# A change to a kernel

A Trainium2 kernel in raw Bass. Each change is traced through the code before it is run; then its result is given, and at the end why.

## The inputs

From the reference program:

~~~python
D_MODEL = 2048
BATCH = 1
SEQ = 256
DEPTH = 1
N_MIXERS = 4
GROUP_WIDTH = D_MODEL // N_MIXERS
GDN_HEADS = 4
GDN_HEAD_DIM = GROUP_WIDTH // GDN_HEADS
MLSTM_HEADS = 4
MLSTM_HEAD_DIM = GROUP_WIDTH // MLSTM_HEADS
RGLRU_BLOCKS = 4
RGLRU_BLOCK_DIM = GROUP_WIDTH // RGLRU_BLOCKS
RGLRU_C = 8.0
RWKV_HEAD_DIM = 64
RWKV_HEADS = GROUP_WIDTH // RWKV_HEAD_DIM
RWKV_DECAY_LORA = 64
RWKV_A_LORA = 64
RWKV_GATE_LORA = 128
CONV_WIDTH = 4
CHUNK = 64
FFN_HIDDEN = -(-8 * D_MODEL // (3 * 256)) * 256
NORM_EPS = 1e-6
RWKV_LN_EPS = 64e-5
GDN_COLS = 4 * GROUP_WIDTH + 2 * GDN_HEADS
MLSTM_COLS = 4 * GROUP_WIDTH + 2 * MLSTM_HEADS
RGLRU_COLS = 2 * GROUP_WIDTH
RWKV_COLS = 3 * GROUP_WIDTH + RWKV_DECAY_LORA + RWKV_A_LORA + RWKV_GATE_LORA
IN_COLS = GDN_COLS + MLSTM_COLS + RGLRU_COLS + RWKV_COLS
MIXER_SPLITS = [GDN_COLS, GDN_COLS + MLSTM_COLS, GDN_COLS + MLSTM_COLS + RGLRU_COLS]
_first_inputs = first_inputs
_narrow_inputs = first_inputs
MEM_LEN = 256
def setup_inputs(seed=0):
    out = dict(first_inputs(seed))
    for name, value in second_inputs(seed + 1).items():
        if name != "x":
            out[name + "_2"] = value
    return out
def setup_inputs(seed=0):
    import zlib
    import numpy as np
    out = dict(_drawn_inputs(seed))
    spreads = {}
    factors = {'mem_2': 8.0,
     'norm_in_g_2': 8.0,
     'norm_mem_g_2': 8.0,
     'w_in_2': 8.0,
     'w_mem_kv_2': 8.0,
     'w_proj_a_2': 8.0,
     'w_proj_b_2': 8.0,
     'w_proj_m_2': 8.0,
     'w_out_2': 8.0}
    for name, (base, spread) in spreads.items():
        noise = np.random.default_rng([zlib.crc32(name.encode()), seed]).standard_normal(out[name].shape)
        drawn = base * np.exp(spread * noise) if base else spread * noise
        out[name] = __import__('jax').numpy.asarray(drawn.astype(out[name].dtype))
    for name, factor in factors.items():
        out[name] = (out[name] * factor).astype(out[name].dtype)
    return out
~~~

## The kernel

This version passes the check below. Parts that the changes do not touch are left out, as marked.

~~~python
from collections import namedtuple
from contextlib import ExitStack
from functools import partial
import numpy as np
import concourse.bass as bass
from concourse import mybir
ALU = mybir.AluOpType
ACT = mybir.ActivationFunctionType
F32 = mybir.dt.float32
F32R = mybir.dt.float32r
AX_X = mybir.AxisListType.X
MUL, ADD, SUB, MAX, MIN, BYP = ALU.mult, ALU.add, ALU.subtract, ALU.max, ALU.min, ALU.bypass
# ... lines 13 to 64 left out
    tab, at = np.zeros((128, 3 * 128), np.float32), [0, 0]
# ... lines 66 to 82 left out
        self.sem, self.n, self.value = sem, 0, {}
    def tick(self, *name):
        self.n += 1
        if name:
            assert self.value.setdefault(name, self.n) == self.n, name
        return self.sem, 1
    def at(self, *name):
        return self.sem, self.value[name]
# ... lines 91 to 93 left out
    def at(self, *name):
        return self.sem, self.value.get(name, 1)
# ... lines 96 to 101 left out
        before = self.order[self.n - n] if self.n >= n else None
# ... lines 103 to 116 left out
class Lane:
    def __init__(self, steps, ends, counts, unit, parts, leads=False):
        self.steps, self.ends, self.counts, self.leads = steps, ends, counts, leads
        self.unit, self.parts, self.i, self.open = unit, parts, 0, set()
    def step(self, n=1):
        for _ in range(n):
# ... lines 123 to 130 left out
    def upto(self, tag, more=0):
        while self.i <= self.ends[tag] + more:
            i = self.i
            self.step()
            assert self.i > i, tag
    def stage(self, name):
        n, halts = 0, self.counts.setdefault(name, [])
        if self.leads:
            del halts[:]
        for pace in self.parts[name](self) if name in self.parts else ():
            if self.leads:
                halts.append((pace, self.i))
            yield self.along(halts[n])
            n += 1
        if self.leads and not halts:
            halts.append((None, self.i))
        while n < len(halts):
            yield self.along(halts[n])
            n += 1
        self.open.add(name)
# ... lines 151 to 156 left out
        for _ in self.stage(name):
            pass
    def weave(self, stage, n):
        due = 0.0
        for pace in stage:
            due += n if pace is None else pace
            while self.i < len(self.steps) and due >= self.steps[self.i].block.cols / 512:
                cost, i = self.steps[self.i].block.cols / 512, self.i
                self.step()
                due -= cost
                if self.i == i:
                    due = 0.0
# ... lines 169 to 175 left out
        for n, _ in enumerate(self.stage(name)):
# ... lines 177 to 180 left out
def small_mixers(L):
# ... lines 182 to 189 left out
    split = L.stage("mix3")
    for _ in L.stage("rglru"):
# ... lines 192 to 198 left out
    for _ in split:
# ... lines 200 to 202 left out
        for n, _ in enumerate(L.stage(f"mix{m}")):
# ... lines 204 to 209 left out
    for _ in L.stage("mem"):
# ... lines 211 to 218 left out
def course(L):
    L.run("begin")
    L.weave(L.stage("norm"), 1)
    L.run("params")
    L.run("turn")
    L.weave(L.stage("gates"), 2)
    side = beside_rwkv(L)
    while not L.done("w3"):
        next(side)
        L.step(4)
    L.weave(L.both(L.stage("rwkv"), side, "w3"), 1.5)
    L.weave(L.both(L.stage("gdn"), small_mixers(L), "rwkv"), 3.5)
    L.run("mix0")
    for q in range(4):
        L.upto(f"o{q}.0")
        L.step(3)
        L.weave(L.stage(f"split1.{q}"), 1)
    L.run("stat1")
    L.run("gains")
    L.open.add("c_in")
    for q in range(4):
        L.upto(f"d{NG - 1}.{q}")
        L.step(3)
        L.weave(L.stage(f"split2.{q}"), 1)
    L.weave(L.stage("stat2"), 2)
    for _ in L.stage("xf"):
        L.step(2)
    L.open.add("z_in")
    L.step(12)
    L.run("mk")
    L.step(12)
    L.run("mv")
# ... lines 251 to 257 stand in the diff
    L.upto("p3.2")
    L.run("xc")
    L.step(3)
    L.weave(L.stage("mgsplit.1"), 1)
    L.upto("q3")
    L.run("final")
def program(nc, I, out):
    ctx = ExitStack()
    with ctx:
        def sb(name, shape, dt=F32):
            return ctx.enter_context(nc.sbuf_tensor(name, shape, dt))
        def sem(name):
            return ctx.enter_context(nc.semaphore(name))
        nS = sb("nS", [128, 16, 2, T], F32R)
# ... lines 272 to 288 left out
        def v3(o, a, b):
            return AR[:, o:o + a * b].rearrange("p (a b) -> p a b", a=a)
# ... lines 291 to 309 left out
        def ts(tt):
            return slice(128 * tt, 128 * tt + 128)
        ident, ones = mask(C_ID), mask(C_ONE)
        PP = [ctx.enter_context(nc.psum_tensor(f"pp{k}", [128, 2, 512], F32)) for k in range(2)]
        PS = [PP[k // 2][:, k % 2, :] for k in range(4)] + [
# ... lines 315 to 317 left out
        s_c, s_an, s_i, s_p, s_h, s_w, s_w2, s_o = (sem(f"s_{n}") for n in ("c", "an", "i", "p", "h", "w", "w2", "o"))
        s_xr, s_w3 = ([sem(f"s_{n}{k}") for k in range(2)] for n in ("xr", "w3"))
        s_mt, s_hT, s_rT = sem("s_mt"), sem("s_hT"), sem("s_rT")
        s_m = [sem(f"s_m{k}") for k in range(4)]
        s_x = [sem(f"s_x{k}") for k in range(6)]
        s_first = [sem(f"s_first{k}") for k in range(3)]
        s_raw = [sem(f"s_raw{k}") for k in range(NRAW)]
        s_mh, s_mr = ([sem(f"s_{n}{g}") for g in range(4)] for n in ("mh", "mr"))
        s_kv, s_xf, s_fin, s_mk, s_mv, s_xc, s_gf, s_gn = (sem(f"s_{n}") for n in ("kv", "xf", "fin", "mk", "mv", "xc", "gf", "gn"))
        steps_of = {n: sem(f"s_{n}") for n in (
            "hi", "lo", "use", "drain_a", "drain_v", "pool", "nx_p", "nx_a", "nx_v", "gt_p", "gt_a", "gt_v",
# ... lines 329 to 337 stand in the diff
        GU = MIXo + 4096
        GW = 3 + T
        MU = GU + 12 * GW
        MVo = MU + 8 * GW
# ... lines 342 to 357 left out
        yS = alias("yS", 0, [128, 20, 2, T])
# ... lines 359 to 365 left out
        XB, XG = v3(XBo, 2, D), v3(SC, 2, D)
# ... lines 367 to 378 left out
        grows = [grow[:, k, :] for k in range(5)]
        QA, KA, VA = v3(0, 8, T), v3(2048, 8, T), v3(4096, 2, 1024)
        QB, KB, VB = v3(0, 12, T), v3(3072, 12, T), v3(6144, 2, 1536)
        ZA, ZB, ZM = v3(10240, 2, 1024), v3(12288, 2, 512), v3(13312, 2, 1024)
# ... lines 383 to 388 stand in the diff
        neg = [cm[:, 256 + 128 * k:384 + 128 * k] for k in range(6)]
        cosT, sinT, cosR, sinR = (cm[:, 1024 + 128 * k:1152 + 128 * k].rearrange("p (t d) -> p t d", t=2) for k in range(4))
        assert SCR + 2048 <= NAR and 25088 + 512 <= NAR
        pcol, at = {}, [0, 0]
# ... lines 393 to 399 left out
            c = pcol[name] + k
            return prm[:, c:c + 1]
        def in_quarters(tile, tt):
# ... lines 403 to 408 stand in the diff
                    e.dma_start(to[32 * j:32 * j + 32, :, 128 * i:128 * i + 128], of[32 * i:32 * i + 32, :, 128 * j:128 * j + 128]).then_inc(
                        done, 16)
        def y_of(k, tt):
            return (ZA[:, tt, ts(k)] if k < 8 else ZB[:, tt, ts(k - 8)] if k < 12 else ZM[:, tt, ts(k - 12)])
        blocks, steps, units, halves = [], [], [], []
        def block(tag, W, nk, cols, x, mode="M", gate=None, by="A"):
            if mode == "M" and cols == 512:
                for name, c in (("." + tag, slice(0, 256)), (tag, slice(256, 512))):
                    block(name, W[:, c], nk, 256, x, mode, gate, by)
                return
            pos, first_k = 0, 12 if tag == "kv3" else 0
            B = Block(len(blocks), tag, W, nk, cols, mode, x, by)
# ... lines 421 to 487 left out
        half_end = {s.block.tag: s.half + 1 for s in steps if s.last}
        kind = {B.tag: "".join(c for c in B.tag if c.isalpha()) for B in blocks}
# ... lines 490 to 507 left out
        def tensor(e, S, ring, lane):
            hi, lo, use, drain_a, drain_v = S["hi"], S["lo"], S["use"], S["drain_a"], S["drain_v"]
# ... lines 510 to 513 left out
            tr_p, sp_v, st_v = (S[n] for n in ("tr_p", "sp_v", "st_v"))
            at_p, at_a, at_v, pool = (S[n] for n in ("at_p", "at_a", "at_v", "pool"))
# ... lines 516 to 522 left out
            def turn(mk, name, pieces):
                b = take(*name)
                for n, s in enumerate(pieces):
                    t = e.transpose(b[:, 128 * n:128 * n + 128], s, ident)
                t.then_inc(*mk.tick(*name))
            met = set()
            def operand(x, k):
                if x == "x":
                    return nS[:, k, 0, :], nS[:, k, 1, :], nx_v.at("lo", k)
                if x == "mem":
                    return nS[:, k, 0, :], nS[:, k, 1, :], (s_mr[k // 4], 16)
                if x[0:3] == "mix":
                    y = 4 * int(x[3:]) + k
                    return nS[:, y, 0, :], nS[:, y, 1, :], sp_v.at("mix", y)
                if x[0] == "h":
                    g = int(x[1:])
                    d = 4 * (g % 2) + k
                    return hS[:, d, 0, :], hS[:, d, 1, :], drain_v.at("h", g, k // 2 if g == NG - 1 else 1)
                if x == "x1":
# ... lines 542 to 549 stand in the diff
                    turn(tr_p, ("h", g, b), [hF[:, tt, ts(2 * b + n)] for n in range(2) for tt in range(2)])
            def turn_rope(tag):
                for tt in range(2):
                    e.wait_ge(*drain_v.at("rope", tag, tt))
                    turn(tr_p, ("rope", tag, tt), [ropeT[:, tt, ts(n)] for n in range(4)])
            late, t_of = [], [None]
            def token_tile(o, j, XH, XL, WH, WL, first, last):
                mm(o, XH[:, ts(j)], WH, first, False)
                mm(o, XH[:, ts(j)], WL, False, False)
                t_of[0] = mm(o, XL[:, ts(j)], WH, False, last)
            def unit(i):
                B, _, h, k, kk, pos, first, last, opens, closes = steps[i]
                pr = 2 * (B.n % 2)
                bk = PS[pr:pr + 2]
                if first and B.n >= 2:
                    was = blocks[B.n - 2]
                    e.wait_ge(*(drain_a if was.by == "A" and was.mode != "M" else drain_v).at(was.tag))
# ... lines 567 to 593 left out
                elif B.tag == "q3" and k >= 8:
                    token_tile(bk[0][:, :], 0, XH, XL, WH, WL, False, last)
                    late.append((h, closes, XH, XL, WH, WL))
                    if last:
                        t_of[0].then_inc(*use.tick("q3", 0))
                        for h_, closes_, *op in late:
                            token_tile(bk[1][:, :], 1, *op, False, h_ == h and closes_)
                            if closes_:
                                t_of[0].then_inc(*use.tick(h_))
# ... lines 603 to 607 left out
                if closes:
                    t.then_inc(*use.tick(h))
# ... lines 610 to 663 left out
            def square(L):
# ... lines 665 to 673 left out
            def lam(L):
# ... lines 675 to 977 left out
            def gdn(L):
# ... lines 979 to 1060 left out
            def rglru(L):
# ... lines 1062 to 1080 left out
            def stat2(L):
                for _ in range(3):
                    yield 1
            def split1(q):
                def go(L):
                    e.wait_ge(*drain_v.at(f"o{q}.0"))
                    for k in range(4 * q, 4 * q + 4):
                        turn(tr_p, ("x1", k), [XB[:, tt, ts(k)] for tt in range(2)])
                        if k % 2:
                            yield 2
                return go
            def split2(q):
                def go(L):
                    e.wait_ge(*drain_v.at(f"d{NG - 1}.{q}"))
                    for k in range(4 * q, 4 * q + 4):
                        turn(tr_p, ("x2", k), [XB[:, tt, ts(k)] for tt in range(2)])
# ... lines 1097 to 1109 stand in the diff
                        if k % 4 == 0:
                            e.wait_ge(*drain_v.at("mg", k // 4, 1))
                        turn(tr_p, ("mg", k), [mg[:, tt, ts(k + n)] for n in range(2) for tt in range(2)])
                        if k % 4:
                            yield 2
                return go
            def split(n):
                def go(L):
                    for _ in range(n):
                        yield
                return go
            P_, PT = v2(SCR, 768), v2(SCR + 768, 768)
            def score(c, scores, values):
                n = len(scores)
                for a in range(0, n, 4):
# ... lines 1125 to 1128 left out
                    t.then_inc(*at_p.tick(c, "s", a))
# ... lines 1130 to 1134 left out
            def weigh(c, scores, values):
# ... lines 1136 to 1140 left out
                t.then_inc(*at_p.tick(c, "o"))
# ... lines 1142 to 1169 left out
            def attB(L):
                L.upto("kb2", 10)
                e.wait_ge(*drain_a.at("kb2", "T", 1))
                heads = []
                for j in range(4):
                    for tt in range(2):
                        at_ = [(4 * g + j, s) for g in range(3) for s in range(tt + 1)]
                        heads.append((("B", j, tt), [[(KB[:, h, ts(s)], QB[:, h, ts(tt)])] for h, s in at_],
                                      [VB[:, s, ts(h)] for h, s in at_]))
                yield from attend(heads, 2.4)
            course(lane(unit, {
# ... lines 1181 to 1187 stand in the diff
            gt_p, gt_a, gt_v, me_p, me_a, me_v = (S[n] for n in ("gt_p", "gt_a", "gt_v", "me_p", "me_a", "me_v"))
            rw_p, rw_a, rw_v, ml_p, ml_a, ml_v = (S[n] for n in ("rw_p", "rw_a", "rw_v", "ml_p", "ml_a", "ml_v"))
            gd_p, gd_a, gd_v, rg_p, rg_a, rg_v = (S[n] for n in ("gd_p", "gd_a", "gd_v", "rg_p", "rg_a", "rg_v"))
            tr_p, sp_a, sp_v, st_a, st_v = (S[n] for n in ("tr_p", "sp_a", "sp_v", "st_a", "st_v"))
            at_p, at_a, at_v, fn_a, fn_v = (S[n] for n in ("at_p", "at_a", "at_v", "fn_a", "fn_v"))
            act = e.activation
            sent = [0]
            def high_first(n):
                e.wait_ge(s_first[n], 16)
                e.copy(ringH[:, 0, w_parts[n]], raw[:, 0, w_parts[n]]).then_inc(*(hi.tick(0) if n == 2 else hi.tick("first", n)))
            def high(h):
                u, h0, nh, cols, _ = halves[h]
                e.wait_ge(s_raw[u % NRAW], 16 * (u // NRAW + 1))
                if h >= NSPL:
                    e.wait_ge(*use.at(h - NSPL))
                e.copy(ringH[:, h % NSPL, 0:nh * cols], raw[:, u % NRAW, h0 * cols:(h0 + nh) * cols]).then_inc(*hi.tick(h))
            def drain(B):
                tag, what, bk = B.tag, kind[B.tag], PS[2 * (B.n % 2):2 * (B.n % 2) + 2]
                e.wait_ge(*use.at(half_end[tag] - 1))
# ... lines 1207 to 1227 left out
                if what == "qm":
                    e.wait_ge(*pool.at("xf", 7))
                if what in ("va", "vb", "za", "zb", "zm", "s"):
                    e.wait_ge(*st_v.at("r2"))
                if what == "s":
# ... lines 1233 to 1238 left out
                    else:
                        e.wait_ge(*at_v.at(("M", 3, 1), "o"))
                if B.mode == "M":
                    e.copy(rows_of_pair(tag), PP[B.n % 2][:, :, 0:T]).then_inc(*drain_a.tick(tag))
                    return
                for b in range(2):
# ... lines 1245 to 1260 left out
                    last = b == 1
                    row = None if tag in scaled else r1 if what == "fg" else rx if what == "m" else rm if what == "kv" else r2
                    act(dst, src, f, scale=row[:, b:b + 1] if row is not None else 1.0).then_inc(
                        *drain_a.tick(*(() if last else ("b0",)), tag))
            def square(x, q, b, sums, to, *name):
                if st_a.n:
                    e.wait_ge(*st_a.now())
                act(to, x[:, b, 512 * q:512 * q + 512], ACT.Square, accum_out=sums[:, b, q:q + 1]).then_inc(*st_a.tick(*name, q, b))
            def squares(B):
                what = kind[B.tag]
                x, to, name = (XB, junk, "x1") if what == "o" else (XC, junk3, "x3")
                for b in range(2):
                    e.wait_ge(*drain_v.at(*(("b0",) if b == 0 else ()), B.tag))
                    square(x, int(B.tag[1]), b, ss, to, name)
            def high_h(g):
                if g >= 2:
                    e.wait_ge(*use.at(half_end[f"d{g - 2}.3"] - 1))
                for b in range(2):
                    d = 4 * (g % 2) + 2 * b
                    e.wait_ge(*tr_p.at("h", g, b))
                    e.copy(hS[:, d:d + 2, 0, :], ps3(ring.of("h", g, b), 2)).then_inc(*drain_a.tick("h", g, b))
            def high_crossed(g):
                d = 4 * (g % 2)
                if g >= 2:
                    e.wait_ge(*use.at(half_end[f"d{g - 2}.3"] - 1))
                e.wait_ge(s_hT, 256 * (g + 1))
                for tt in range(2):
                    e.copy(hS[:, d:d + 4, 0, ts(tt)].rearrange("p k (i c) -> p i k c", c=32), by_quarter(hT, tt)).then_inc(
# ... lines 1289 to 1304 left out
            def unit(i):
# ... lines 1306 to 1310 left out
                if s.last:
                    B = s.block
# ... lines 1313 to 1404 left out
            def lam(L):
                Eq, lam = small[:, 44:48], prm[:, pcol["rglru_lambda"]:pcol["rglru_lambda"] + 4]
# ... lines 1407 to 1549 left out
            def gdn(L):
# ... lines 1551 to 1598 left out
                for ch in range(2):
                    e.wait_ge(*gd_p.at("vn", ch))
                    e.copy(v3(SC + 1024 * 6 + 512 * ch, 4, 128), ps3(ring.of("gd", "vn", ch), 4)).then_inc(*gd_a.tick("vn", ch))
# ... lines 1602 to 1623 left out
            def rglru(L):
# ... lines 1625 to 1658 left out
            def split(name, dst, src, ks, ready):
                def go(L):
                    for k in ks:
                        ready(k)
                        e.copy(dst[:, k, 0, :], src(k)).then_inc(*sp_a.tick(name, k))
                        yield
                return go
            def mix_ready(k):
                e.wait_ge(*use.at(half_end["kv3"] - (7 if k >= 12 else 1)))
                e.wait_ge(*(rw_v.at(1, "yw") if k >= 12 else rg_v.at(1, "end") if k >= 8 else ml_v.at("end") if k >= 4 else
                            gd_v.at("end")))
            def split1(q):
                def go(L):
                    for k in range(4 * q, 4 * q + 4):
                        e.wait_ge(*tr_p.at("x1", k))
                        act(xS[:, k, 0, :], ring.of("x1", k)[:, 0:T], ACT.Copy, scale=pc("ffn_norm", k)).then_inc(
                            *sp_a.tick("x1", k))
                        if k % 2:
                            yield
                return go
            def split2(q):
                def go(L):
                    e.wait_ge(*st_v.at("gg"))
                    for k in range(4 * q, 4 * q + 4):
                        e.wait_ge(*tr_p.at("x2", k))
                        act(nS[:, k, 0, :], ring.of("x2", k)[:, 0:T], ACT.Copy, scale=gg[:, k:k + 1]).then_inc(*sp_a.tick("x2", k))
                        if k == 4 * q + 3:
                            for b in range(2):
                                e.wait_ge(*drain_v.at(*(("b0",) if b == 0 else ()), f"d{NG - 1}.{q}"))
                                square(XB, q, b, ss, junk, "x2")
                            for b in range(2):
                                e.wait_ge(*pool.at("xg", q, b))
                                square(XG, q, b, ssg, junk, "x2g")
# ... lines 1692 to 1697 stand in the diff
                        e.wait_ge(*tr_p.at(name, k))
                        e.copy(dst[:, k:k + 2, 0, :], ps3(ring.of(name, k), 2)).then_inc(*sp_a.tick(name, k))
                        if k % 4:
                            yield
                return go
# ... lines 1703 to 1705 left out
            def stat2(L):
# ... lines 1707 to 1711 left out
            def weights(c, n):
                s_ = small[:, 64 + 3 * slot[c]:64 + 3 * slot[c] + 3]
                Pn = P_[:, 0:128 * n]
                e.wait_ge(*at_v.at(c, "m"))
                act(Pn, Pn, ACT.Exp, bias=s_[:, 0:1], accum_out=s_[:, 1:2]).then_inc(*at_a.tick(c, "e"))
            def turned(c, n):
                for a in range(0, n, 4):
                    m1 = min(a + 4, n)
                    e.wait_ge(*at_p.at(c, "t", a))
                    e.copy(PT[:, 128 * a:128 * m1], ring.of(c, "t", a)[:, 0:128 * (m1 - a)]).then_inc(*at_a.tick(c, "t", a))
# ... lines 1722 to 1739 left out
            def attB(L):
                L.upto("kb2", 10)
                yield from attend([(("B", j, tt), 3 * (tt + 1)) for j in range(4) for tt in range(2)])
            def final(L):
                act(small[:, 126:127], small[:, 127:128], ACT.Sqrt).then_inc(*fn_a.tick())
                for tt in range(2):
                    e.wait_ge(*drain_v.at(*(("b0",) if tt == 0 else ()), "q3"))
                    square(XC, 3, tt, ss, junk3, "x3")
# ... lines 1748 to 1752 left out
            course(lane(unit, {
                "norm": norm, "scan": scan, "mem": mem, "lambda": lam, "square": squares_of_memory, "rwkv": rwkv, "mlstm": mlstm,
                "gdn": gdn, "gelu": gelu, "rglru": rglru,
                **{f"mix{m}": split("mix", nS, lambda k: mix[:, k, :], range(4 * m, 4 * m + 4), mix_ready) for m in range(4)},
# ... lines 1757 to 1763 stand in the diff
            hi, lo, use, drain_a, drain_v, pool = S["hi"], S["lo"], S["use"], S["drain_a"], S["drain_v"], S["pool"]
            nx_p, nx_a, nx_v = S["nx_p"], S["nx_a"], S["nx_v"]
            gt_p, gt_a, gt_v, me_p, me_a, me_v = (S[n] for n in ("gt_p", "gt_a", "gt_v", "me_p", "me_a", "me_v"))
            rw_p, rw_a, rw_v, ml_p, ml_a, ml_v = (S[n] for n in ("rw_p", "rw_a", "rw_v", "ml_p", "ml_a", "ml_v"))
            gd_p, gd_a, gd_v, rg_p, rg_a, rg_v = (S[n] for n in ("gd_p", "gd_a", "gd_v", "rg_p", "rg_a", "rg_v"))
            tr_p, sp_a, sp_v, st_a, st_v = (S[n] for n in ("tr_p", "sp_a", "sp_v", "st_a", "st_v"))
            at_p, at_a, at_v, fn_a, fn_v = (S[n] for n in ("at_p", "at_a", "at_v", "fn_a", "fn_v"))
            tt2, tsc, stt = e.tensor_tensor, e.tensor_scalar, e.scalar_tensor_tensor
            cut = [0]
            def own(mk):
                e.wait_ge(*mk.now())
            def low_first(n):
                name, c = ((0,) if n == 2 else ("first", n)), w_parts[n]
                e.wait_ge(*hi.at(*name))
                tt2(ringL[:, 0, c], raw[:, 0, c], ringH[:, 0, c].bitcast(F32), SUB).then_inc(*lo.tick(*name))
            def low(h):
# ... lines 1780 to 1782 left out
                tt2(ringL[:, h % NSPL, o], raw[:, u % NRAW, h0 * cols:(h0 + nh) * cols], ringH[:, h % NSPL, o].bitcast(F32),
                    SUB).then_inc(*lo.tick(h))
            def drain(B):
                tag, what, bk = B.tag, kind[B.tag], PS[2 * (B.n % 2):2 * (B.n % 2) + 2]
                if B.mode == "M":
                    e.wait_ge(*drain_a.at(tag))
                    rows = rows_of_pair(tag)
                    tt2(rows, rows, PP[B.n % 2][:, :, T:2 * T], ADD).then_inc(*drain_v.tick(tag))
                    return
                if tag != "q3":
                    e.wait_ge(*use.at(half_end[tag] - 1))
                for b in range(2):
                    if tag == "q3":
                        e.wait_ge(*(use.at(half_end[tag] - 1) if b else use.at("q3", 0)))
# ... lines 1797 to 1801 left out
                    elif what == "p":
# ... lines 1803 to 1809 left out
                        if br:
                            own(drain_v)
                            tt2(m_, m_, prd, ADD).then_inc(*drain_v.tick(*(("mg", n, b) if br == 2 else ())))
                    elif what in roped:
                        rope(tag, b, bk[b])
                    else:
                        q = int(tag[1] if what == "o" else tag[-1])
                        c = slice(512 * q, 512 * q + 512)
                        x = (XC if what == "q" else XB)[:, b, c]
# ... lines 1819 to 1823 left out
                        if what in ("d", "o"):
                            own(drain_v)
                        tt2(x, x, bk[b][:, :], ADD).then_inc(*drain_v.tick(*name))
                        if tag == "q3":
# ... lines 1828 to 1833 stand in the diff
                    if g:
                        e.wait_ge(s_hT, 256 * g)
                    for tt in range(2):
                        e.transpose(by_quarter(hQ, tt), in_quarters(hF, tt)).then_inc(*drain_v.tick("hQ", g, tt))
                for b in range(2):
                    c = slice(512 * int(tag[-1]), 512 * int(tag[-1]) + 512)
                    if what == "q" and tag != "q3":
# ... lines 1841 to 1851 left out
            def mean(mv, name, last, sums, dst, eps):
                e.wait_ge(*st_a.at(*last))
# ... lines 1854 to 1856 left out
            def rope(tag, tt, ps):
# ... lines 1858 to 1871 left out
                if tag in crossed:
                    own(drain_v)
                    e.transpose(by_quarter(ropeR, tt), in_quarters(ropeT, tt)).then_inc(*drain_v.tick("turned", tag, tt))
            def unit(i):
# ... lines 1876 to 1879 left out
                        cut[0] += 1
                elif s.half > 2 and s.kk == LATE[s.block.cols]:
                    while cut[0] < min(s.half + NSPL, len(halves)):
                        low(cut[0])
# ... lines 1884 to 1889 stand in the diff
                    for tt in range(2):
                        rows = hS[:, d:d + 4, :, ts(tt)].rearrange("p k s (i c) -> p s i k c", c=32)
                        e.wait_ge(*drain_a.at("h", g, tt))
                        tt2(rows[:, 1], by_quarter(hT, tt), rows[:, 0].bitcast(F32), SUB).then_inc(*drain_v.tick("h", g, tt))
                if s.pos == 4 and s.block.n and blocks[s.block.n - 1].tag == f"fu{NG - 1}":
                    g = NG - 1
                    for b in range(2):
                        d = 4 * (g % 2) + 2 * b
                        e.wait_ge(*drain_a.at("h", g, b))
                        tt2(hS[:, d:d + 2, 1, :], ps3(ring.of("h", g, b), 2), hS[:, d:d + 2, 0, :].bitcast(F32), SUB).then_inc(
                            *drain_v.tick("h", g, b))
                        ring.free(drain_v.now(), "h", g, b)
            def to_lo(key, src, ma, mv, gain, put):
                for n in range(8):
                    for j in range(2):
# ... lines 1905 to 1907 left out
                        stt(out=ol, in0=src[:, k, :], scalar=gain(k), in1=oh.bitcast(F32), op0=MUL,
                            op1=SUB).then_inc(*mv.tick("lo", k))
# ... lines 1910 to 1917 left out
            def norm(L):
# ... lines 1919 to 1926 left out
                tt2(gL, wsm.rearrange("p k (g h) -> p k g h", g=4), gH.bitcast(F32), SUB).then_inc(*gt_v.tick("gl"))
# ... lines 1928 to 1933 left out
            def scan(L):
# ... lines 1935 to 1974 left out
                tt2(e_[0:4, :], b[0:4, 0:T], m_[0:4, :], SUB).then_inc(*gt_v.tick("e"))
# ... lines 1976 to 1985 left out
                stt(out=m_[0:4, :], in0=m_[0:4, :], scalar=-1.0, in1=zr[0:4, :], op0=MUL, op1=SUB).then_inc(*gt_v.tick())
# ... lines 1987 to 1990 left out
            def lam(L):
                Lp, Eq, Sv, S2, Pq, Hq = (small[:, 40 + 4 * k:44 + 4 * k] for k in range(6))
                lam = prm[:, pcol["rglru_lambda"]:pcol["rglru_lambda"] + 4]
# ... lines 1994 to 2023 left out
            def square(L):
# ... lines 2025 to 2383 left out
            def gdn(L):
# ... lines 2385 to 2498 left out
            def rglru(L):
# ... lines 2500 to 2528 left out
            def split(name, dst, src, ks):
                def go(L):
                    for k in ks:
                        e.wait_ge(*sp_a.at(name, k))
                        tt2(dst[:, k, 1, :], src(k), dst[:, k, 0, :].bitcast(F32), SUB).then_inc(*sp_v.tick(name, k))
                        yield
                return go
# ... lines 2536 to 2540 left out
            def stat2(L):
# ... lines 2542 to 2564 left out
            def scaled_split(name, dst, pname, ks):
                def go(L):
                    for k in ks:
                        e.wait_ge(*sp_a.at(name, k))
                        stt(out=dst[:, k, 1, :], in0=ring.of(name, k)[:, 0:T], scalar=pc(pname, k) if pname else gg[:, k:k + 1],
                            in1=dst[:, k, 0, :].bitcast(F32), op0=MUL, op1=SUB).then_inc(*sp_v.tick(name, k))
                        ring.free(sp_v.now(), name, k)
# ... lines 2572 to 2577 stand in the diff
                        e.wait_ge(*sp_a.at(name, k))
                        tt2(dst[:, k:k + 2, 1, :], ps3(ring.of(name, k), 2), dst[:, k:k + 2, 0, :].bitcast(F32), SUB).then_inc(
                            *sp_v.tick(name, k))
                        ring.free(sp_v.now(), name, k)
                        if k % 4:
                            yield
                return go
            def gains(L):
# ... lines 2586 to 2590 left out
            def score(c, masks, o, scale):
# ... lines 2592 to 2594 left out
                for a in range(0, n, 4):
                    b = ring.of("att", c, "s", a)
                    e.wait_ge(*at_p.at(c, "s", a))
# ... lines 2598 to 2602 left out
                    t.then_inc(*at_v.tick())
                    ring.free(at_v.now(), "att", c, "s", a)
                own(at_v)
                e.tensor_reduce(s_[:, 0:1], Pn, AX_X, MAX, negate=True).then_inc(*at_v.tick(c, "m"))
            def one_over_sum(c, *_):
                s_ = small[:, 64 + 3 * slot[c]:64 + 3 * slot[c] + 3]
                e.wait_ge(*at_a.at(c, "e"))
                e.reciprocal(s_[:, 2:3], s_[:, 1:2]).then_inc(*at_v.tick(c, "r"))
            def weigh(c, masks, o, scale):
                s_ = small[:, 64 + 3 * slot[c]:64 + 3 * slot[c] + 3]
                b = ring.of("att", c, "o")
                e.wait_ge(*at_v.at(c, "r"))
                e.wait_ge(*at_p.at(c, "o"))
                stt(out=o, in0=b[:, 0:o.shape[-1]], scalar=s_[:, 2:3], in1=o, op0=MUL, op1=MUL).then_inc(*at_v.tick(c, "o"))
# ... lines 2617 to 2627 left out
            def attA(L):
# ... lines 2629 to 2632 left out
                yield from attend([(("A", h, tt), [neg[C_TRI] if s == tt else None for s in range(tt + 1)], ZA[:, tt, ts(h)],
                                    128.0 ** -0.5) for h in range(8) for tt in range(2)])
            def attM(L):
# ... lines 2636 to 2638 left out
                yield from attend([(("M", h, tt), [None, None], ZM[:, tt, 256 * h:256 * h + 256], rq[:, tt:tt + 1])
                                   for h in range(4) for tt in range(2)])
            def attB(L):
                L.upto("kb2", 10)
                e.wait_ge(*drain_a.at("zb0"))
# ... lines 2644 to 2656 stand in the diff
            nx_p, rw_p, me_v, nx_v, gd_p, gd_a, gd_v, rg_a, rg_v, ml_v, sp_v, at_v = (
                S[n] for n in ("nx_p", "rw_p", "me_v", "nx_v", "gd_p", "gd_a", "gd_v", "rg_a", "rg_v", "ml_v", "sp_v", "at_v"))
            tr_p, st_a, st_v = S["tr_p"], S["st_a"], S["st_v"]
            hm = hold["mem_hold"].rearrange("p (a b c) -> p a b c", a=16, b=2)
            def unit(i):
                s = steps[i]
                tag = s.block.tag
                if tag == "r0" and s.k % 4 == 3:
                    g = s.k // 4
                    e.wait_ge(*use.at(s.half))
                    e.wait_ge(s_mh[g], 16)
                    e.dma_start(nS[:, 4 * g:4 * g + 4, :, :].bitcast(F32), hm[:, 4 * g:4 * g + 4, :, :]).then_inc(s_mr[g], 16)
                if s.last and tag[0] == "w":
# ... lines 2670 to 2672 left out
                    e.wait_ge(*nx_v.at("rb"))
                    e.tensor_tensor(wU[:, k:k + 2, 1:], wU[:, k:k + 2, 1:], bc(rxb, 2), MUL).then_inc(*pool.tick(tag))
                if s.last and tag.strip(".") in scaled:
                    e.wait_ge(*(drain_v if s.block.mode == "M" else drain_a).at(tag))
# ... lines 2677 to 2682 stand in the diff
                    if g:
                        e.wait_ge(*drain_v.at("h", g - 1, 1))
                    cross(e, hT, hQ, s_hT)
                if s.last and tag in crossed:
                    n = crossed.index(tag)
                    e.wait_ge(*drain_v.at("turned", tag, 1))
                    e.wait_ge(*(drain_a.at(crossed[n - 1], "T", 1) if n else (s_xf, 32)))
                    cross(e, landed, ropeR, s_rT)
                if s.last and tag[0:2] == "kv":
                    q = int(tag[2:])
                    e.wait_ge(*(pool if q < 2 else drain_a).at(tag))
                    if q < 2:
                        e.dma_start(hold["mk_hold"][:, 1024 * q:1024 * q + 1024], v2(SGo, 1024)).then_inc(s_kv, 16)
# ... lines 2696 to 2698 left out
            def begin(L):
# ... lines 2700 to 2705 left out
            def lam(L):
# ... lines 2707 to 2714 left out
            def square(L):
# ... lines 2716 to 2721 left out
            def gdn(L):
# ... lines 2723 to 2742 left out
            def rglru(L):
# ... lines 2744 to 2756 left out
            def gains(L):
# ... lines 2758 to 2761 left out
            def split2(q):
                def go(L):
                    for b in range(2):
                        c = slice(512 * q, 512 * q + 512)
                        e.wait_ge(s_gf, 16)
                        e.wait_ge(*drain_v.at(*(("b0",) if b == 0 else ()), f"d{NG - 1}.{q}"))
                        e.tensor_tensor(XG[:, b, c], XB[:, b, c], gfb[:, c], MUL).then_inc(*pool.tick("xg", q, b))
                    yield
                return go
            def finals(L):
                e.wait_ge(*st_v.at("rx2"))
                e.wait_ge(*tr_p.at("x2", 15))
                e.wait_ge(*st_a.at("x2", 3, 1))
                e.wait_ge(*pool.at("xg", 3, 1))
                for n in range(8):
                    tt, c = n // 4, slice(512 * (n % 4), 512 * (n % 4) + 512)
                    e.tensor_scalar(XB[:, tt, c], XG[:, tt, c], r1[:, tt:tt + 1], None, MUL).then_inc(*pool.tick("xf", n))
                    yield
                    if n % 4 == 3:
                        e.wait_ge(*pool.at("xf", n))
                        e.dma_start(hold["xf_hold"][:, D * tt:D * tt + D], XB[:, tt, :]).then_inc(s_xf, 16)
            def mk(L):
                e.wait_ge(s_kv, 64)
                e.dma_start(v2(17408, 2048), hold["mk_hold"]).then_inc(s_mk, 16)
                yield
            def mv(L):
                e.dma_start(v2(19456, 2048), hold["mv_hold"]).then_inc(s_mv, 16)
                yield
            def xc(L):
                e.wait_ge(*drain_v.at("p3.2"))
                e.wait_ge(s_xf, 32)
                e.dma_start(v2(0, 4096), hold["xf_hold"]).then_inc(s_xc, 16)
# ... lines 2794 to 2800 stand in the diff
            fn_a, fn_v = S["fn_a"], S["fn_v"]
            freed = [0]
            def load(u):
                src, nu, cols = units[u]
                e.dma_start(raw[:, u % NRAW, 0:nu * cols].rearrange("p (k n) -> p k n", k=nu), src).then_inc(s_raw[u % NRAW], 16)
            def unit(i):
# ... lines 2807 to 2809 left out
                while freed[0] < min(s.half + NSPL - 1, len(halves)):
                    u, *_, last = halves[freed[0]]
# ... lines 2812 to 2815 left out
            def begin(L):
# ... lines 2817 to 2862 left out
            def gdn(L):
# ... lines 2864 to 2873 left out
            def rglru(L):
# ... lines 2875 to 2886 left out
            def att(*tags):
                def go(L):
                    for tag, n in tags:
                        L.upto(tag, n)
                    yield
# ... lines 2892 to 2910 left out
        for n, mk in marks.items():
# ... lines 2912 to 2951 left out
~~~

## The check

Each version is built for the chip and then run in the instruction-level simulator with its race detector on. The run must end, and the outputs must be finite and agree with the reference within bounds. A version can fail by a data race, a semaphore race, a deadlock, NaN or inf, wrong values, a read of memory that it has not written, or a refusal by the build. The simulator fills memory that was never written with NaN and refuses most reads of bytes that still belong to an earlier tile.

## Change 1, to the kernel above

~~~diff
--- before.py
+++ after.py
@@ -251,7 +251,10 @@
     L.weave(L.stage("attA"), 1.5)
     L.weave(L.stage("attM"), 1.5)
     L.weave(L.stage("attB"), 1.5)
-    for n in range(5):
+    for n in (0, 1):
+        L.weave(L.stage(f"ysplit.{n}"), 1)
+    L.upto("s1.0", 5)
+    for n in (2, 3, 4):
         L.weave(L.stage(f"ysplit.{n}"), 1)
     L.upto("s3.2")
     L.weave(L.stage("mgsplit.0"), 1)
@@ -329,9 +332,14 @@
             "me_p", "me_a", "me_v", "rw_p", "rw_a", "rw_v", "ml_p", "ml_a", "ml_v", "gd_p", "gd_a", "gd_v", "rg_p", "rg_a",
             "rg_v", "tr_p", "sp_a", "sp_v", "st_a", "st_v", "at_p", "at_a", "at_v", "fn_a",
             "fn_v")}
+        over = ["ys.0", "ys.1", "ys.3", "ys.4", "ys.2", "mg.0", "mg.1", "mg.2"]
+        s_out = sem("s_out")
+        s_over = {n: sem(f"s_over_{n}") for n in over}
         hold = {}
         for nm, n in (("mem_hold", 8192), ("mk_hold", 2048), ("mv_hold", 2048), ("xf_hold", 4096)):
             hold[nm] = nc.dram_tensor(nm, [128, n], F32).ap()
+        for n in over:
+            hold[n] = nc.dram_tensor("hop_" + n.replace(".", "_"), [128, 1024], F32).ap()
         def alias(name, off, shape):
             return nc.alloc_sbuf_tensor_at(name, shape, dtype=F32R, offset=off0 + 4 * off)
         MIXo = 0
@@ -383,6 +391,10 @@
         QM, MKc, MVc = v3(15360, 8, T), v3(17408, 8, T), v3(19456, 2, 1024)
         SCR = 21504
         mg, prd = v3(15360, 2, D), v2(25088, 512)
+        mg_in = v3(10240, 2, 512)
+        ys_of = [ZA[:, :, 0:512], ZA[:, :, 512:1024], ZB, ZM[:, :, 0:512], ZM[:, :, 512:1024]]
+        ys_in = [v3(o, 2, 512) for o in (15360, 16384, SCR, 17408, 18432)]
+        ys_pos = {("s0.0", 6): 0, ("s0.0", 8): 1, ("s0.1", 2): 3, ("s0.1", 6): 4}
         ropeT, ropeR = v3(23040, 2, 512), v3(24064, 2, 512)
         assert 7680 + 1024 <= XBo
         XC, ot = v3(0, 2, D), v3(8192, 2, D)
@@ -403,6 +415,14 @@
             return tile[:, tt, :].rearrange("p (k j r) -> p j k r", j=4, r=32)
         def by_quarter(tile, tt):
             return tile[:, tt, :].rearrange("p (j k c) -> p j k c", j=4, c=32)
+        def hop(e, name, to, of):
+            d = hold[name]
+            e.dma_start(d.rearrange("p (t n) -> p t n", t=2), of).then_inc(s_out, 16)
+            e.wait_ge(s_out, 16 * (1 + over.index(name)))
+            for j in range(4):
+                piece = d.rearrange("(i p) (t j c) -> j p t i c", i=4, t=2, j=4)[j]
+                for t in range(2):
+                    e.dma_start(to[32 * j:32 * j + 32, t, :].rearrange("p (i c) -> p i c", i=4), piece[:, t]).then_inc(s_over[name], 16)
         def cross(e, to, of, done):
             for i in range(4):
                 for j in range(4):
@@ -542,8 +562,10 @@
                     return xS[:, k, 0, :], xS[:, k, 1, :], sp_v.at("x1", k)
                 if x[0] == "y":
                     y = int(x[1:]) + k
-                    return yS[:, y, 0, :], yS[:, y, 1, :], sp_v.at("ys", y - y % 2)
-                return nS[:, k, 0, :], nS[:, k, 1, :], sp_v.at(x, k - k % 2 if x == "mg" else k)
+                    return yS[:, y, 0, :], yS[:, y, 1, :], sp_v.at("ys", y // 4, 1)
+                if x == "mg":
+                    return nS[:, k, 0, :], nS[:, k, 1, :], sp_v.at("mg", *((k // 4, 1) if k < 12 else (k - k % 2,)))
+                return nS[:, k, 0, :], nS[:, k, 1, :], sp_v.at(x, k)
             def turn_h(g):
                 e.wait_ge(*drain_v.at(f"fu{g}"))
                 for b in range(2):
@@ -1097,13 +1119,6 @@
                         if k % 2:
                             yield 2
                 return go
-            def ysplit(n4):
-                def go(L):
-                    e.wait_ge(*at_v.at(("B", 3, 1), "o"))
-                    for k in range(4 * n4, 4 * n4 + 4, 2):
-                        turn(tr_p, ("ys", k), [y_of(k + n, tt) for n in range(2) for tt in range(2)])
-                    yield 2
-                return go
             def mgsplit(k0, k1):
                 def go(L):
                     for k in range(k0, k1, 2):
@@ -1181,7 +1196,7 @@
                 "norm": norm, "gates": gates, "scan": scan, "lambda": lam, "square": square, "stat2": stat2, "mem": mem, "rwkv": rwkv, "mlstm": mlstm, "gdn": gdn,
                 "gelu": gelu, "rglru": rglru, **{f"mix{m}": split(4) for m in range(4)}, **{f"split1.{q}": split1(q) for q in range(4)},
                 **{f"split2.{q}": split2(q) for q in range(4)}, "xf": split(8), "attA": attA, "attM": attM, "attB": attB,
-                **{f"ysplit.{n}": ysplit(n) for n in range(5)}, "mgsplit.0": mgsplit(0, 12), "mgsplit.1": mgsplit(12, 16)}))
+                **{f"ysplit.{n}": stat2 for n in range(5)}, "mgsplit.0": split(6), "mgsplit.1": mgsplit(12, 16)}))
         def scalar(e, S, ring, lane):
             hi, use, drain_a, drain_v, pool = S["hi"], S["use"], S["drain_a"], S["drain_v"], S["pool"]
             nx_p, nx_a, nx_v = S["nx_p"], S["nx_a"], S["nx_v"]
@@ -1692,6 +1707,23 @@
                         if k % 2:
                             yield
                 return go
+            def ysplit(n):
+                def go(L):
+                    e.wait_ge(*at_v.at(("B", 3, 1), "o"))
+                    e.wait_ge(s_over[f"ys.{n}"], 128)
+                    for tt in range(2):
+                        rows = yS[:, 4 * n:4 * n + 4, 0, ts(tt)].rearrange("p k (i c) -> p i k c", c=32)
+                        e.copy(rows, by_quarter(ys_of[n], tt)).then_inc(*sp_a.tick("ys", n, tt))
+                    yield
+                return go
+            def mgsplit(L):
+                e.wait_ge(*use.at(half_end["s3.2"] - 1))
+                for n in range(3):
+                    e.wait_ge(s_over[f"mg.{n}"], 128)
+                    for tt in range(2):
+                        rows = nS[:, 4 * n:4 * n + 4, 0, ts(tt)].rearrange("p k (i c) -> p i k c", c=32)
+                        e.copy(rows, by_quarter(mg[:, :, 512 * n:512 * n + 512], tt)).then_inc(*sp_a.tick("mg", n, tt))
+                        yield
             def pair_split(name, dst, k0, k1):
                 def go(L):
                     for k in range(k0, k1, 2):
@@ -1757,7 +1789,7 @@
                 "stat1": stat1,
                 **{f"split1.{q}": split1(q) for q in range(4)}, "stat2": stat2, **{f"split2.{q}": split2(q) for q in range(4)},
                 "attA": attA, "attM": attM, "attB": attB,
-                **{f"ysplit.{n}": pair_split("ys", yS, 4 * n, 4 * n + 4) for n in range(5)}, "mgsplit.0": pair_split("mg", nS, 0, 12),
+                **{f"ysplit.{n}": ysplit(n) for n in range(5)}, "mgsplit.0": mgsplit,
                 "mgsplit.1": pair_split("mg", nS, 12, 16),
                 "final": final}))
         def vector(e, S, ring, lane):
@@ -1828,6 +1860,14 @@
                             own(drain_v)
                             tt2(ot[:, b, c], x, gnb[:, c], MUL).then_inc(*drain_v.tick("ot", q, b))
                             finish(b)
+                if what == "p" and tag[-1] == "2" and tag != "p3.2":
+                    n = int(tag[1])
+                    own(drain_v)
+                    if n:
+                        e.wait_ge(s_over[f"mg.{n - 1}"], 128)
+                    for tt in range(2):
+                        e.transpose(by_quarter(mg_in, tt), in_quarters(mg[:, :, 512 * n:512 * n + 512], tt)).then_inc(
+                            *drain_v.tick("turned", f"mg.{n}", tt))
                 if tag in h_crossed:
                     g = h_crossed.index(tag)
                     own(drain_v)
@@ -1884,6 +1924,9 @@
                         cut[0] += 1
                 if s.last and (s.block.by == "V" or s.block.mode == "M"):
                     drain(s.block)
+                if (s.block.tag, s.pos) in ys_pos:
+                    n = ys_pos[s.block.tag, s.pos]
+                    turn_y(n, ("A", 7, 1) if n < 2 else ("M", 3, 1))
                 if s.pos == 4 and kind[s.block.tag] == "fu" and s.block.tag != "fu0":
                     g = int(s.block.tag[2:]) - 1
                     d = 4 * (g % 2)
@@ -2572,6 +2615,26 @@
                         if k % 2:
                             yield
                 return go
+            def ysplit(n):
+                def go(L):
+                    for tt in range(2):
+                        rows = yS[:, 4 * n:4 * n + 4, :, ts(tt)].rearrange("p k s (i c) -> p s i k c", c=32)
+                        e.wait_ge(*sp_a.at("ys", n, tt))
+                        tt2(rows[:, 1], by_quarter(ys_of[n], tt), rows[:, 0].bitcast(F32), SUB).then_inc(*sp_v.tick("ys", n, tt))
+                    yield
+                return go
+            def turn_y(n, c):
+                e.wait_ge(*at_v.at(c, "o"))
+                for tt in range(2):
+                    e.transpose(by_quarter(ys_in[n], tt), in_quarters(ys_of[n], tt)).then_inc(*at_v.tick("turned", f"ys.{n}", tt))
+            def mgsplit(L):
+                for n in range(3):
+                    for tt in range(2):
+                        rows = nS[:, 4 * n:4 * n + 4, :, ts(tt)].rearrange("p k s (i c) -> p s i k c", c=32)
+                        e.wait_ge(*sp_a.at("mg", n, tt))
+                        tt2(rows[:, 1], by_quarter(mg[:, :, 512 * n:512 * n + 512], tt), rows[:, 0].bitcast(F32), SUB).then_inc(
+                            *sp_v.tick("mg", n, tt))
+                        yield
             def pair_split(name, dst, k0, k1):
                 def go(L):
                     for k in range(k0, k1, 2):
@@ -2644,13 +2707,15 @@
                 dm = [(C_TRI, C_UP), (C_TRI4, C_MOD4), (C_TRI16, C_MOD16)]
                 yield from attend([(("B", j, tt), [neg[dm[g][0 if s == tt else 1]] for g in range(3) for s in range(tt + 1)],
                                     ZB[:, tt, ts(j)], 128.0 ** -0.5) for j in range(4) for tt in range(2)])
+                e.wait_ge(*at_p.at(("B", 3, 1), "o"))
+                turn_y(2, ("B", 3, 1))
             course(lane(unit, {
                 "norm": norm, "gates": gates, "scan": scan, "mem": mem, "lambda": lam, "square": square, "rwkv": rwkv, "mlstm": mlstm, "gdn": gdn, "gelu": gelu, "rglru": rglru,
                 **{f"mix{m}": split("mix", nS, lambda k: mix[:, k, :], range(4 * m, 4 * m + 4)) for m in range(4)}, "stat1": stat1,
                 **{f"split1.{q}": scaled_split("x1", xS, "ffn_norm", range(4 * q, 4 * q + 4)) for q in range(4)},
                 "stat2": stat2, **{f"split2.{q}": scaled_split("x2", nS, None, range(4 * q, 4 * q + 4)) for q in range(4)}, "gains": gains,
                 "attA": attA, "attM": attM, "attB": attB,
-                **{f"ysplit.{n}": pair_split("ys", yS, 4 * n, 4 * n + 4) for n in range(5)}, "mgsplit.0": pair_split("mg", nS, 0, 12),
+                **{f"ysplit.{n}": ysplit(n) for n in range(5)}, "mgsplit.0": mgsplit,
                 "mgsplit.1": pair_split("mg", nS, 12, 16)}))
         def gpsimd(e, S, ring, lane):
             use, drain_a, drain_v, pool, nx_a, me_a = (S[n] for n in ("use", "drain_a", "drain_v", "pool", "nx_a", "me_a"))
@@ -2677,6 +2742,14 @@
                     e.wait_ge(*(me_v if kind[tag] == "kv" else nx_v).at("rb"))
                     rows = rows_of_pair(tag) if s.block.mode == "M" else rows_of(tag)
                     e.tensor_tensor(rows, rows, bc(rmb if kind[tag] == "kv" else rxb, rows.shape[1]), MUL).then_inc(*pool.tick(tag))
+                if (tag, s.pos) in ys_pos:
+                    n = ys_pos[tag, s.pos]
+                    e.wait_ge(*at_v.at("turned", f"ys.{n}", 1))
+                    hop(e, f"ys.{n}", ys_of[n], ys_in[n])
+                if s.last and kind[tag] == "p" and tag[-1] == "2" and tag != "p3.2":
+                    n = int(tag[1])
+                    e.wait_ge(*drain_v.at("turned", f"mg.{n}", 1))
+                    hop(e, f"mg.{n}", mg[:, :, 512 * n:512 * n + 512], mg_in)
                 if s.last and tag in h_crossed:
                     g = h_crossed.index(tag)
                     e.wait_ge(*drain_v.at("hQ", g, 1))
@@ -2794,7 +2867,12 @@
                 e.wait_ge(*at_v.at(("B", 3, 1), "o"))
                 e.dma_start(gnb, I["norm_final_g_2"].rearrange("(a n) -> a n", a=1).broadcast_to([128, D])).then_inc(s_gn, 16)
                 yield
-            course(lane(unit, {"begin": begin, "lambda": lam, "square": square, "gdn": gdn, "rglru": rglru, "gains": gains, "xf": finals, **{f"split2.{q}": split2(q) for q in range(4)}, "mk": mk, "mv": mv, "xc": xc}))
+            def attB(L):
+                for _ in range(20):
+                    yield
+                e.wait_ge(*at_v.at("turned", "ys.2", 1))
+                hop(e, "ys.2", ys_of[2], ys_in[2])
+            course(lane(unit, {"begin": begin, "attB": attB, "lambda": lam, "square": square, "gdn": gdn, "rglru": rglru, "gains": gains, "xf": finals, **{f"split2.{q}": split2(q) for q in range(4)}, "mk": mk, "mv": mv, "xc": xc}))
         def sync(e, S, ring, lane):
             lo, rw_p, rg_p, rg_v, me_v = (S[n] for n in ("lo", "rw_p", "rg_p", "rg_v", "me_v"))
             hm = hold["mem_hold"].rearrange("p (a b c) -> p a b c", a=16, b=2)
~~~

### Trace

1. Hunks in order.
- Course: `ysplit` 0 and 1, then `L.upto("s1.0", 5)`, then 2, 3, 4.
- Semaphores `s_out` and eight `s_over`; eight DRAM buffers [128,1024].
- Names `mg_in` (10240..11264), `ys_of`, `ys_in`, `ys_pos`.
- Helper `hop`.
- `operand` waits renamed for "y" and "mg".
- Tensor loses its `ysplit` turns; `mgsplit.0` becomes `split(6)`.
- Scalar and vector get new `ysplit` and `mgsplit`; vector gets `turn_y` and a transpose after p0.2, p1.2, p2.2.
- gpsimd issues the hops and has an `attB` stage.

2. Is the two-part transpose right? `in_quarters` gives the element at token 32i+c, feature 128k+32j+r. The 32x32 transpose puts it at partition 32i+r, column 128j+32k+c. The hop stores rows (i p) and columns (t j c) with c = 128, then reads `[j]` into `to[32 * j:32 * j + 32, t, :]` as (i c). So it lands at partition 32j+r, column 128i+32k+c. The consumer pairs `by_quarter`, whose first index is now i, with `"p k (i c) -> p i k c"`. The result is feature 128k+32j+r, token 32i+c. First trip i=j=0, middle i=1, j=2 (rows 32..63 to partitions 64..95) and last i=j=3 all agree.

3. Counts. Each hop issues 4·2 reads of 16, which is 128, and consumers wait for 128. The DRAM write waits for `16 * (1 + over.index(name))`: ys.0 16, ys.1 32, ys.3 48, ys.4 64, ys.2 80, mg.0 96, mg.2 128. Only one increment of `s_out` is in flight at a time. The full 16 means that the data has landed, as the Trainium skill's DMA page states, so the DRAM read-back is ordered.

4. Can ys.2 be issued before ys.4? The gpsimd `attB` yields 20 times and then hops. The printed keys put ys.4 at ("s0.1", 6). If halt 20 fell before that step, the wait for 80 would see 64 at most and hang. `attend`, the block order and the halt positions are left out, so this stays open.

5. What does vector overwrite in `turn_y`? ys_in[0] and [1] are 15360..17408, exactly QM; [3] and [4] are 17408..19456, exactly MKc. Tensor reads both in attM. The wait for n < 2 is only ("A",7,1). However `attB` begins with `L.upto("kb2", 10)`, after attM in the course, and vector's `weigh` for every M head waits for `at_p.at(c, "o")`. If s0.0 pos 6 lies after attM, these waits cover the tensor reads. The position cannot be confirmed from printed lines. For [3] and [4] the wait names ("M",3,1).

6. ys_in[2] is 21504..22528, over P_ (21504..22272) and the start of PT. PT is read by tensor's last weigh. `e.wait_ge(*at_p.at(("B", 3, 1), "o"))` stands before `turn_y(2, ...)`, which closes it; P_ was consumed earlier in that chain. Whether an s drain writes SCR is in left-out lines.

7. The hop writes back over its own source in ZA, ZB or ZM. It waits for `at_v.at("turned", ..., 1)`, the second transpose, so both token halves have been read. Tensor no longer reads these tiles, since its `ysplit` turns are gone. The new scalar reader waits for 128.

8. yS is 0..10240, over QB, KB and VB. Scalar waits for `at_v.at(("B", 3, 1), "o")`; vector follows `sp_a.at("ys", n, tt)`. Tensor waits for `sp_v.at("ys", y // 4, 1)`: y=0 gives group 0, y=9 group 2, y=19 group 4, and all five are ticked under those names.

9. Does p0.0's drain overwrite ys_in while a hop still reads it? mg block 0 is 15360..15872 and 17408..17920, over ys_in[0] and ys_in[3]. ys.0 is ordered through tensor's operand wait. For ys.3 the edge is vector's own `ysplit.2`, which waits for `sp_a` and so for the `s_over` of ys.2, whose hop gpsimd issues after its wait for ys.3's store. That needs p0.0's last step to come after s1.0 plus five steps. If p0.0 ended earlier, nothing printed would order it. The split at "s1.0", 5 fits a p0.0 that is still running, but the list of blocks is left out.

10. The same delay may hang. If p0.1 ended before s1.0+5, vector's drain would wait for tensor, tensor for ys.2, and ys.2 for vector's later stage. With p0.0 as the block after s1.0, only ys.0 and ys.1 are needed in those steps, and these are split beforehand. The order again decides.

11. mg path. After p0.2, `own(drain_v)` orders the in-place adds before the transpose. `mg_in` 10240..11264 covers parts of ys_of[0] and [1]; scalar's reads of them precede vector's `ysplit` waits. For n = 1 and 2 vector waits for `s_over[f"mg.{n - 1}"]` at 128, which implies that the earlier `mg_in` read finished. For n = 0 no earlier hop uses it.

12. mgsplit: scalar waits for the use of s3.2 before it overwrites nS, and for each mg hop; vector waits for `sp_a`. Scalar and vector yield six times against tensor's six halts; scalar and vector `ysplit` yield once against three. `operand` uses `(k // 4, 1)` for k < 12 and `(k - k % 2,)` for k = 12..15, matching both producers. The old tensor turn at k = 8 already needed p2.2 drained about there, so mg.2 is not newly out of order.

13. `ot` is 8192..12288, over `mg_in`. It is written from q0 on, which follows scalar's wait on mg.2. Transposes are SBUF to SBUF in 32x32 blocks, legal on VectorE, and the DMAs touch no PSUM. Removed tensor turns take their ring slots and frees with them, as `pair_split` for 0..12 and for ys is gone too.

14. Weighing: layouts, counts, names and aliases close. What remains is placement: 20 halts, s0.0 pos 6, s1.0+5. No printed line shows any of these failing. The riskiest new access is p0.0's drain over ys_in[3], closed by vector's `e.wait_ge(*sp_a.at("ys", n, tt))` if the stage comes first. The forecast is a pass, with a race as the first alternative and a hang next.

Verdict before the run: it passes the check (chance of passing: 66 in 100).

### Result

The version passed the check.

## Why change 1 passed

A near version deadlocked:

~~~text
DeadlockException: Deadlock detected!
simulate(): machine quiescent with 46 timeline(s) still parked — deadlock:
  core 0 I-11386: parked on SemWait { wait: SyncWait { sync_type: semaphore, id: 176, ant_name: Some("s_sp_v"), wait_mode: sem_ge_imm, wait_value: Some(54), wait_reg: None }, receive_overhead_ns: 29 }
  core 0 I-11404:
~~~

From that version to this one:

~~~diff
--- before.py
+++ after.py
@@ -333,5 +333,5 @@
             "rg_v", "tr_p", "sp_a", "sp_v", "st_a", "st_v", "at_p", "at_a", "at_v", "fn_a",
             "fn_v")}
-        over = [f"{n}.{q}" for n, count in (("ys", 5), ("mg", 3),) for q in range(count)]
+        over = ["ys.0", "ys.1", "ys.3", "ys.4", "ys.2", "mg.0", "mg.1", "mg.2"]
         s_out = sem("s_out")
         s_over = {n: sem(f"s_over_{n}") for n in over}
~~~

The fragile place is the shared counter in `hop`. Each hop adds 16 to `s_out`, then waits for `16 * (1 + over.index(name))`, so by the code `over` must list the names in the order gpsimd issues the hops. `ys_pos` issues ys.0, ys.1, ys.3, ys.4; `attB` adds ys.2; the mg hops follow. The passing list has exactly that order, giving waits of 16, 32, 48, 64, 80, 96, 112, 128, each met by the hop's own store.

In the near version the list ran ys.0 to ys.4. The third hop issued, ys.3, then waits for 64 while only 48 has been posted. Gpsimd cannot pass it, so ys.4 and ys.2 are never issued. The message shows `s_sp_v` parked at 54. The printed ticks give 16 each for mix, x1 and x2, which is 48, then two per ys group: 54 is ("ys", 2, 1), the tick tensor's `operand` needs for group 2. Groups 0 and 1 could land; group 2 could not. That the parked instruction is tensor's is likely, since the message names no engine. A wait that nothing can meet would hang a chip as well (not run).

The trace in hindsight. The forecast was right. Step 3 decided it: it recounted the `s_out` waits against issue order, the very line the near version gets wrong, and step 4 asked about ys.2 against ys.4. Step 7 is false in "The hop writes back over its own source": the hop reads `ys_in[n]` and writes `ys_of[n]`, which was the source of the transpose. Step 11 is false in "For n = 0 no earlier hop uses it": 10240..11264 is the first token half of ZA, which hops ys.0 and ys.1 write; scalar's waits on `s_over` order them. Steps 4, 5, 9 and 10 rested on left-out block order and halt positions; the pass settles those doubts for the simulator only.

To carry over. When several transfers share one counting semaphore and each wait value comes from a name's place in a list, write out the real issue order on that engine, across unit hooks and stages, and match it to the list entry by entry.
